# A change to a kernel

A Trainium2 kernel in raw Bass. Each change is traced through the code before it is run; then its result is given, and at the end why.

## The inputs

From the reference program:

~~~python
D_MODEL = 1024
BATCH = 1
SEQ = 256
DEPTH = 2
HEAD_DIM = 64
ROPE_THETA = 10000.0
RET_HEADS = 4
RET_DK = 64
RET_DV = 64
RET_CHUNK = 128
SWA_Q_HEADS = 6
SWA_KV_HEADS = 2
SWA_WINDOW = 128
SWA_BLOCK = 128
MLA_HEADS = 6
MLA_Q_RANK = 384
MLA_KV_RANK = 256
MLA_NOPE = 64
MLA_ROPE = 32
MLA_V = 64
MLA_BLOCK = 128
RET_W = RET_HEADS * RET_DV
SWA_W = SWA_Q_HEADS * HEAD_DIM
MLA_W = MLA_HEADS * MLA_V
D_MIX = RET_W + SWA_W + MLA_W
IN_SIZES = (
    RET_HEADS * RET_DK,
    RET_HEADS * RET_DK,
    RET_W,
    RET_W,
    SWA_Q_HEADS * HEAD_DIM,
    SWA_KV_HEADS * HEAD_DIM,
    SWA_KV_HEADS * HEAD_DIM,
    MLA_Q_RANK,
    MLA_KV_RANK,
    MLA_ROPE,
)
IN_COLS = sum(IN_SIZES)
N_EXPERTS = 16
N_GROUPS = 4
EXPERTS_PER_GROUP = N_EXPERTS // N_GROUPS
TOP_K = 2
D_EXPERT = 256
DEEPNORM_ALPHA = (2 * DEPTH) ** 0.25
DEEPNORM_BETA = (8 * DEPTH) ** -0.25
LN_EPS = 1e-5
RMS_EPS = 1e-6
NEG_INF = -1e30
DEPTH_2 = 1
N_ATTN_HEADS = 8
ATTN_WIDTH = N_ATTN_HEADS * HEAD_DIM
def setup_inputs(seed=0):
    out = dict(first_inputs(seed))
    for name, value in second_inputs(seed + 1).items():
        if name != "x":
            out[name + "_2"] = value
    return out
def setup_inputs(seed=0):
    import zlib
    import numpy as np
    out = dict(_drawn_inputs(seed))
    spreads = {}
    factors = {'ret_gn_w': 8.0,
     'swa_sinks': 8.0,
     'mla_q_norm_w': 5.343,
     'mla_kv_norm_w': 5.265,
     'norm1_g_2': 4.31,
     'conv_b_2': 6.33,
     'b_rg_2': 38.221,
     'b_ig_2': 32.626,
     'q_norm_g_2': 8.0,
     'k_norm_g_2': 8.0,
     'norm2_g_2': 9.439}
    for name, (base, spread) in spreads.items():
        noise = np.random.default_rng([zlib.crc32(name.encode()), seed]).standard_normal(out[name].shape)
        drawn = base * np.exp(spread * noise) if base else spread * noise
        out[name] = __import__('jax').numpy.asarray(drawn.astype(out[name].dtype))
    for name, factor in factors.items():
        out[name] = (out[name] * factor).astype(out[name].dtype)
    return out
~~~

## The kernel

This version passes the check below. Parts that the changes do not touch are left out, as marked.

~~~python
from contextlib import ExitStack
import numpy as np
import concourse.bass as bass
from concourse import mybir
P = 128
SEQ, D, NL = 256, 1024, 2
T = SEQ // P
KD = D // P
HD = 64
RET_H, SWA_H, SWA_KV, MLA_H = 4, 6, 2, 6
Q_RANK, KV_RANK, NOPE, ROPE_D, MLA_VD = 384, 256, 64, 32, 64
DQ = NOPE + ROPE_D
N_EXP, N_GRP, D_EXP = 16, 4, 256
PER_GRP = N_EXP // N_GRP
N_SLOT = N_GRP + 1
N_UNIT = N_SLOT * PER_GRP
# ... lines 17 to 33 left out
LAYER_JOBS = [
    ("xT0", 0), ("xT1", 1), ("xT2", 2), ("xT3", 3),
    ("lat0", 6), ("lat1", 7), ("lat2", 5),
    ("swa_v", 2), ("ret_q", 4), ("ret_k", 0), ("lat_ssq", 1),
    ("swa_q01", 3), ("swa_q2k", 2), ("ret_vg0", 4), ("ret_vg1", 0),
    ("ret_q_swap", 1), ("ret_k_swap", 3), ("mla_kr", 2),
    ("swa_s1_0", 6), ("swa_s1_1", 7), ("swa_s1_2", 5), ("swa_s0_0", 4), ("swa_s0_1", 0),
    ("mla_q0", 2), ("mla_q1", 1), ("mla_q2", 3),
    ("mla_k0", 6), ("mla_k1", 7), ("mla_k2", 5), ("mla_v0", 4), ("mla_v1", 0),
    ("mla_s1_0", 2), ("mla_s1_1", 1), ("mla_s1_2", 3), ("mla_s0_0", 6), ("mla_s0_1", 7),
    ("ret_s0", 5), ("ret_s1", 4), ("ret_s2", 0), ("ret_s3", 5),
    ("swa_pT0", 4), ("swa_pT1", 0), ("swa_pT2", 4), ("swa_pT3", 0), ("swa_pT4", 4), ("swa_pT5", 0),
    ("swa_o0", 6), ("swa_o1", 7), ("ret_o", 5), ("ret_oT", 4),
    ("mix0", 0), ("mix1", 1), ("mix2", 2), ("mix3", 3),
    ("mla_pT0", 6), ("mla_pT1", 4), ("mla_pT2", 6), ("mla_pT3", 4), ("mla_pT4", 6), ("mla_pT5", 4),
    ("mla_o0", 7), ("mla_o1", 5),
    ("x1T0", 6), ("x1T1", 7), ("x1T2", 5), ("x1T3", 4),
# ... lines 51 to 57 stand in the diff
FINAL_JOBS = [
    ("n1T0", 0), ("n1T1", 1), ("n1T2", 2), ("n1T3", 3),
    ("q0", 6), ("q1", 7), ("k0", 5), ("k1", 4),
    ("ssq0", 0), ("ssq1", 1), ("ssq2", 2), ("ssq3", 3),
    ("xl0", 0), ("z0", 6), ("z1", 7), ("z2", 5), ("z3", 4), ("xl1", 1), ("gl0", 2),
    ("sfx0", 3), ("sfx1", 0), ("sfx2", 1), ("sfx3", 2),
    ("z4", 6), ("z5", 7), ("z6", 5), ("z7", 4), ("gl1", 0),
    ("rg0", 1), ("rg1", 2), ("ig0", 3), ("ig1", 0), ("v0", 6),
    ("sfx4", 7), ("sfx5", 5), ("sfx6", 4), ("sfx7", 7), ("v1", 1),
    ("att0", 2), ("att1", 3),
    ("out0", 0), ("out1", 1), ("out2", 6), ("out3", 4),
    ("n2T0", 2), ("n2T1", 3), ("n2T2", 7), ("n2T3", 5),
    ("m0", 0), ("m1", 1), ("m2", 2), ("m3", 3),
    ("ff0", 6), ("ff1", 7),
]
UNIT_JOBS = ("lat0", "lat1", "lat2", "swa_v", "ret_q", "ret_k", "swa_q01", "swa_q2k")
UNIT_W = (256, 256, 192, 128, 256, 256, 256, 256, 256, 256)
UNITS_OF_SLOT = (4, 3, 3)
PROJ_PAIRS = (0, 512, 1536, 2048, 1024)
PROJ_JOBS = ("q0", "q1", "k0", "k1", "xl0", "xl1", "gl0", "gl1")
REPEATED = {"gu0": N_UNIT // 2, "gu1": N_UNIT // 2, "hT": N_UNIT, "sa0": 3, "sa1": 3,
# ... lines 79 to 101 stand in the diff
    front[N_UNIT - 1] = [("D", *STEPS[n][1:]) for n in (N_UNIT - 2, N_UNIT - 1)]
# ... lines 103 to 119 stand in the diff
BLOCK_KIND = {b: key for key, b in BLOCK_AT.items()}
BLOCKS = sorted(BLOCK_KIND)
def blocks_used():
    order = []
    for n in range(N_UNIT + 2):
        if n < N_UNIT and LAST_STEP[STEPS[n][1:]] == n:
            order.append(BLOCK_AT["A", *STEPS[n][1:]])
        if n >= 2 and LAST_STEP[STEPS[n - 2][1:]] == n - 2 and STEPS[n - 2][2] < PER_GRP - 1:
# ... lines 128 to 144 stand in the diff
    count, where = [0] * 8, {}
    for name, bank in jobs:
        where[name] = (bank, count[bank])
        count[bank] += REPEATED.get(name, 1)
    return where, count
def tables():
    pos = np.arange(SEQ, dtype=np.float32)
    row = np.arange(P)
    def rope_table(dim, first_row):
        half = dim // 2
        inv = (10000.0 ** (-np.arange(0, dim, 2, dtype=np.float32) / np.float32(dim))).astype(np.float32)
        ang = (pos[None, :] * inv[(row - first_row) % half][:, None]).astype(np.float32)
        sign = np.where((row - first_row) % dim < half, -1.0, 1.0)[:, None]
        return np.cos(ang.astype(np.float64)), np.sin(ang.astype(np.float64)) * sign
    def swap_table(dim):
        swap = np.zeros((P, P))
# ... lines 161 to 175 left out
    tie = np.zeros((PER_GRP, PER_GRP))
    for e in range(PER_GRP):
        tie[e, :e] = 1.0
    return {
# ... lines 180 to 190 left out
        "tie": np.broadcast_to(tie.reshape(1, -1), (P, PER_GRP * PER_GRP)),
        "ln_eps": np.full((P, 1), LN_EPS), "rms_eps": np.full((P, 1), RMS_EPS), "one": np.ones((P, 1)),
# ... lines 193 to 198 left out
    def __init__(self, eng, sem, start=0):
        self.eng, self.sem, self.start, self.n = eng, sem, start, 0
# ... lines 201 to 204 left out
def build(nc, a, out):
    ctx = ExitStack()
    with ctx:
        def sb(name, shape):
            return ctx.enter_context(nc.sbuf_tensor(name, shape, F32))
        def sem(name):
            return ctx.enter_context(nc.semaphore(name))
# ... lines 212 to 218 left out
        X = sb("X", [P, T, D])
        XT = region("XT", [P, KD, SEQ])
        LNB = sb("LNB", [P, 2, D])
        WA = region("WA", [P, 9472])
        WE = region("WE", [P, 12480])
        WB = region("WB", [P, KD * D])
        AC = region("AC", [P, 10240])
        small = sb("small", [P, 1440])
        UNIT = 2048
# ... lines 228 to 241 left out
        BH = [over(f"BH{p}", where, word, [P, UNIT]) for p, (where, word) in enumerate((
            ("AC", 0), ("AC", 2 * UNIT), ("WB", 0), ("WB", 2 * UNIT)))]
        BL = [over(f"BL{p}", where, word, [P, UNIT]) for p, (where, word) in enumerate((
            ("AC", UNIT), ("AC", 3 * UNIT), ("WB", UNIT), ("WB", 3 * UNIT)))]
        X1H, X1L = over("X1H", "AC", 0, [P, T, D]), over("X1L", "AC", UNIT, [P, T, D])
        SEL = over("SEL", "XT", 0, [P, T, N_SLOT * P])
        SELT = over("SELT", "WA", 4 * UNIT, [P, N_SLOT * SEQ])
        SMALL_W = P // 2
        XSA = over("XSA", "WA", 0, [P, 2, KD, 2 * P])
        XSB = over("XSB", "WA", 2 * UNIT, [P, 2, 2, KD, P])
        XSC = AC[:, 4 * UNIT:4 * UNIT + KD * SMALL_W].rearrange("p (k q) -> p k q", k=KD)
        Y = [over(f"Y{g}", "WA", g * UNIT, [P, 2, D]) for g in range(N_GRP)]
        YC = over("YC", "AC", 4 * UNIT, [P, 2, D // 2])
# ... lines 255 to 278 left out
        for s in range(2):
            ar = Arena(WE, s * E_SLOT)
            w_gu.append(ar.take(KD, 2 * D_EXP))
            w_dn.append(ar.take(D_EXP // P, D))
# ... lines 283 to 285 left out
        w_out = Arena(WB).take(KD, D)
# ... lines 287 to 313 left out
        conv_u, glT, rgT, igT, lruA = (ar.take(4, SEQ) for _ in range(5))
# ... lines 315 to 318 left out
        square_out = WB[:, 0:D], WA[:, 0:D]
        ln_square = WA[:, 0:D], AC[:, 0:D]
        centred = [WA[:, (1 + t) * D:(2 + t) * D] for t in range(T)], [XT[:, 4 * t:4 * t + 4, :].rearrange("p k n -> p (k n)") for t in range(T)]
# ... lines 322 to 338 left out
        gov, sg = ar.take(T, PER_GRP), ar.take(N_SLOT, PER_GRP)
# ... lines 340 to 350 left out
        tie = tb("tie").rearrange("p (a b) -> p a b", b=PER_GRP)
# ... lines 352 to 359 left out
        in_final, _ = place_jobs(FINAL_JOBS)
# ... lines 361 to 369 left out
        def read(name, l, m=0):
            bank, n = count_of(name, l)
            return psum_read[bank], n + m + 2
        def bank(name):
            return psum[(in_layer if name in in_layer else in_final)[name][0]]
# ... lines 375 to 386 left out
        blk_in = [sem(f"blk_in{s}") for s in range(N_RAW)]
        blk_high, blk_low = ([sem(f"blk_{n}{p}") for p in range(N_PAIR)] for n in ("high", "low"))
        blk_used = sem("blk_used")
        raw_free = sem("raw_free")
        x_ready = sem("x_ready")
        lat_squared, kr_turned = sem("lat_squared"), sem("kr_turned")
        rows_turned = sem("rows_turned")
        rstd_ready = sem("rstd_ready")
        ret_cos, ret_roped = sem("ret_cos"), sem("ret_roped")
        ret_gate_w, uq_turned = sem("ret_gate_w"), sem("uq_turned")
        maxed = {n: sem(f"{n}_maxed") for n in ("swa", "mla")}
        expd = {n: sem(f"{n}_expd") for n in ("swa", "mla")}
        normed = {n: sem(f"{n}_normed") for n in ("swa", "mla")}
        gn_squared, gn_var, gn_logged, gn_rooted, ret_out = (sem(n) for n in (
            "gn_squared", "gn_var", "gn_logged", "gn_rooted", "ret_out"))
        ln_mean, ln_squared, ln_centred, ln_logged, ln_rooted, x1_ready = (sem(n) for n in (
# ... lines 403 to 409 stand in the diff
        xt_high = sem("xt_high")
        hid_ready = sem("hid_ready")
        dve_moe, dve_fin, act_fin = sem("dve_moe"), sem("dve_fin"), sem("act_fin")
        proj_in = [sem(f"proj_in{s}") for s in range(2)]
        proj_high, proj_low = ([sem(f"proj_{n}{s}") for s in range(3)] for n in ("high", "low"))
        rms_rooted, rms_rows = sem("rms_rooted"), sem("rms_rows")
        qk_squared, qk_rstd_ok = sem("qk_squared"), sem("qk_rstd_ok")
        bd_zero, pad_zero, conv_done = sem("bd_zero"), sem("pad_zero"), sem("conv_done")
        consts2 = sem("consts2")
        log1pd, soft, masked_sp = sem("log1pd"), sem("soft"), sem("masked_sp")
        wexp, w_masked = sem("wexp"), sem("w_masked")
        lru_la, lru_at, lru_m2, lru_sq, gel_in, gel_t, lru_mix, sp_lam = (
            sem(n) for n in ("lru_la", "lru_at", "lru_m2", "lru_sq", "gel_in", "gel_t", "lru_mix", "sp_lam"))
        up_in, down_in = [sem(f"up_in{s}") for s in range(2)], [sem(f"down_in{s}") for s in range(2)]
        ff_used, relu_done, stored = sem("ff_used"), sem("relu_done"), sem("stored")
        def token(t):
# ... lines 426 to 433 left out
        def rounded(b, l):
            return blk_high[pair_of(b)], l * split_turns(b) + split_turn_of(b)
        def rested(b, l):
            return blk_low[pair_of(b)], l * split_turns(b) + split_turn_of(b)
        def done_with(b, l):
            kind, rank, j = BLOCK_KIND[b]
            n = LAST_STEP[rank, j]
            if kind == "B":
                return full(f"gu{n % 2}", l, n // 2)
            if b not in USED:
                jobs, m = SLOT_JOBS[STEPS[n][0]]
                return full(jobs[-1], l, m)
            return blk_used, l * len(USED) + USED.index(b) + 1
# ... lines 447 to 458 left out
        def _(sp):
            for t in range(T):
                sp.dma_start(X[:, t, :], a["x"][0, t * P:(t + 1) * P, :]).then_inc(x_in[t], 16)
            for l in range(NL):
# ... lines 463 to 492 left out
                def load_block(b):
                    kind, rank, j = BLOCK_KIND[b]
                    if b - N_RAW in BLOCKS:
                        sp.wait_ge(*(done_with if BLOCK_KIND[b - N_RAW][1] == SMALL_RANK else rested)(b - N_RAW, l))
                    e = bass.ds(group_of[rank] * PER_GRP + j, 1)
                    if kind == "D":
                        src = a["exp_w_down"][bass.ds(l, 1), e].rearrange("o e (c p) n -> p (o e c) n", p=P)
                        dst = raw[b % N_RAW].rearrange("p (c n) -> p c n", c=2)
                    else:
                        rows = slice(0, KD // 2) if kind == "A" else slice(KD // 2, KD)
# ... lines 503 to 510 left out
                for b in BLOCKS:
                    rank = BLOCK_KIND[b][1]
                    if rank not in group_of:
                        group_of[rank] = sp.value_load(ranked_group[0:1, rank:rank + 1], min_val=0, max_val=N_GRP - 1)
                    load_block(b)
            w2 = a["w_in_2"][0].rearrange("(p k) n -> p k n", k=KD)
            for p, col in enumerate(PROJ_PAIRS):
                if p < 2:
                    sp.wait_ge(*rested(BLOCK_AT["BD"[p], LAST_RANK, PER_GRP - 1], NL - 1))
# ... lines 520 to 560 left out
        def _(pool):
# ... lines 562 to 564 left out
            for l in range(NL):
# ... lines 566 to 587 left out
                for n, (src, name) in enumerate(((ret_qT, "ret_q"), (ret_kT, "ret_k"))):
# ... lines 589 to 597 left out
            with nc.allow_non_contiguous_dma(reason="small vectors"):
                for n, name in enumerate(("w_rg_2", "w_ig_2")):
# ... lines 600 to 634 left out
        def _(act):
# ... lines 636 to 646 left out
            def high_up(slot, raw):
                nc.scalar.copy(WH_up[slot], raw).then_inc(high_made[slot], 1)
            def high_down(slot, s, loaded, n):
                act.wait_ge(loaded[s], n * 16)
                nc.scalar.copy(WH_dn[slot], w_dn[s]).then_inc(high_made[slot], 1)
            act.wait_ge(raw0_in, 16)
            act.dma_start(tab[:, P:], a["tables"][:, P:]).then_inc(tab_in, 16)
            def high_proj(u):
# ... lines 655 to 657 left out
                if u < 2:
                    act.wait_ge(*(rested, done_with)[u](BLOCK_AT["D", LAST_RANK, PER_GRP - 3], NL - 1))
# ... lines 660 to 663 left out
                nc.scalar.copy(PH[u % 3][:, :, :], raw_proj(u)).then_inc(proj_high[u % 3], 1)
            def deviations(l, which):
                for t in range(T):
# ... lines 667 to 671 left out
                    nc.scalar.activation(lrs[:, t, :], lrs[:, t, :], ACT.Ln, bias=tb("ln_eps"), scale=1.0 / D).then_inc(ln_logged, 1)
                    act.wait_ge(ln_logged, n)
                    nc.scalar.activation(lrs[:, t, :], lrs[:, t, :], ACT.Exp, scale=-0.5).then_inc(ln_rooted, 1)
            def exp_and_ln():
                nc.scalar.preload_act_table_set("natural_log_exp_and_others")
            for l in range(NL):
                def high_unit(u):
                    if u == 0:
                        act.wait_ge(raw0_in, (l + 1) * 16)
                    elif u % 2 == 0 or u == 1:
                        s = u // 2 % 2
                        loads = ((1, 3, 4), (4, 11))[s][u // 4]
                        act.wait_ge(raw_in[s], l * (RAW_DMAS[s] * 16) + loads * 16)
                    if u >= 3:
                        act.wait_ge(*full(UNIT_JOBS[u - 3], l))
                    nc.scalar.copy(QH[u % 3][:, :, 0:UNIT_W[u]], raw_unit(u)).then_inc(unit_high[u % 3], 1)
# ... lines 688 to 695 stand in the diff
                    act.wait_ge(*full(f"xT{n}", l))
                    nc.scalar.copy(XTH[:, 2 * n:2 * n + 2, :], bank(f"xT{n}")[:, :]).then_inc(xt_high, 1)
                high_unit(1)
                high_unit(2)
                turn = slice(NOPE, P)
                for n, w in ((0, 512), (1, 512), (2, 256)):
                    act.wait_ge(*full(f"lat{n}", l))
                    nc.scalar.activation(lat_sq[:, 2 * n:2 * n + w // SEQ, :], bank(f"lat{n}")[:, 0:w],
                                         ACT.Square).then_inc(lat_squared, 1)
                    high_unit(3 + n)
                act.wait_ge(*full("swa_v", l))
                nc.scalar.copy(swa_v, bank("swa_v")[:, 0:T * P]).then_inc(*took("swa_v"))
                high_unit(6)
                act.wait_ge(*full("ret_q", l))
                nc.scalar.copy(ret_qT, bank("ret_q")[:, :]).then_inc(*took("ret_q"))
                high_unit(7)
                act.wait_ge(*full("ret_k", l))
                nc.scalar.copy(ret_kT, bank("ret_k")[:, :]).then_inc(*took("ret_k"))
# ... lines 714 to 716 left out
                if l == 0:
                    nc.scalar.copy(before_r[:, :], tb("before"))
                    nc.scalar.copy(ones_r[:, :], ones).then_inc(counts_in, 1)
# ... lines 720 to 730 left out
                nc.scalar.copy(swa_kT, bank("swa_q2k")[:, SEQ:2 * SEQ]).then_inc(*took("swa_q2k"))
                for t in range(T):
                    act.wait_ge(*full(f"ret_vg{t}", l))
                    nc.scalar.copy(ret_v[:, t, :], bank(f"ret_vg{t}")[:, 0:256])
                    nc.scalar.activation(ret_g[:, t, :], bank(f"ret_vg{t}")[:, 256:512], ACT.Silu).then_inc(*took(f"ret_vg{t}"))
                act.wait_ge(*full("mla_kr", l))
                nc.scalar.copy(mla_kT[turn, :, :], spread(bank("mla_kr")[turn, 0:SEQ], 1, [P - NOPE, MLA_H, SEQ])).then_inc(*took("mla_kr"))
                exp_and_ln()
                softmax_exp("swa", l, swa_p1, swa_p0, 1.0)
                for n in range(3):
                    act.wait_ge(*full(f"mla_k{n}", l))
                    nc.scalar.copy(mla_kT[0:NOPE, 2 * n:2 * n + 2, :], bank(f"mla_k{n}")[0:NOPE, :]).then_inc(*took(f"mla_k{n}"))
                for t in range(T):
                    act.wait_ge(*full(f"mla_v{t}", l))
                    nc.scalar.copy(mla_v[:, t, :], bank(f"mla_v{t}")[:, 0:MLA_H * MLA_VD]).then_inc(*took(f"mla_v{t}"))
                for h in range(0, 6, 2):
                    act.wait_ge(*full(f"swa_pT{h}", l))
                    nc.scalar.copy(swa_pT[:, h, :], bank(f"swa_pT{h}")[:, 0:3 * P]).then_inc(*took(f"swa_pT{h}"))
                act.wait_ge(*full("swa_o0", l))
                nc.scalar.copy(XT[:, 2:4, :], bank("swa_o0")[:, :]).then_inc(*took("swa_o0"))
                act.wait_ge(*full("swa_o1", l))
                nc.scalar.copy(XT[:, 4, :], bank("swa_o1")[:, 0:SEQ]).then_inc(*took("swa_o1"))
# ... lines 753 to 760 left out
                nc.scalar.copy(XT[:, 0:2, :], bank("ret_oT")[:, :]).then_inc(*took("ret_oT"))
                for h in range(0, 6, 2):
                    act.wait_ge(*full(f"mla_pT{h}", l))
                    nc.scalar.copy(mla_pT[:, h, :], bank(f"mla_pT{h}")[:, 0:3 * P]).then_inc(*took(f"mla_pT{h}"))
                act.wait_ge(*full("mla_o0", l))
                nc.scalar.copy(XT[:, 5:7, :], bank("mla_o0")[:, :]).then_inc(*took("mla_o0"))
                act.wait_ge(*full("mla_o1", l))
                nc.scalar.copy(XT[:, 7, :], bank("mla_o1")[:, 0:SEQ]).then_inc(*took("mla_o1"))
                deviations(l, 0)
                def high_rows(t):
                    act.wait_ge(x1_ready, l * T + t + 1)
                    nc.scalar.copy(X1H[:, t, :], X[:, t, :]).then_inc(rows_high, 1)
                def features_of(n):
                    act.wait_ge(*full(f"x1T{n}", l))
                    nc.scalar.copy(XT[:, 4 * (n % 2):4 * (n % 2) + 4, token(n // 2)], bank(f"x1T{n}")[:, :]).then_inc(*took(f"x1T{n}"))
                for n in range(2):
                    features_of(n)
                high_rows(0)
                features_of(2)
                high_rows(1)
                act.wait_ge(*full("router", l))
                nc.scalar.activation(sc, bank("router")[:, 0:2 * N_EXP], ACT.Exp, scale=-1.0).then_inc(*took("router"))
                def selection_T(n):
                    act.wait_ge(*full(f"selT{n}", l))
                    nc.scalar.copy(SELT[:, n * 512:(n + 1) * 512], bank(f"selT{n}")[:, :]).then_inc(*took(f"selT{n}"))
                for k in range(KD):
                    act.wait_ge(*full(f"ga{k}", l))
                    nc.scalar.copy(XSA[:, 0, k, :], bank(f"ga{k}")[:, 0:2 * P]).then_inc(gathered, 1)
# ... lines 789 to 797 stand in the diff
                def gate_of(n):
                    job, w = f"gu{n % 2}", P if STEPS[n][0] == SMALL else D_EXP
                    act.wait_ge(*full(job, l, n // 2))
                    nc.scalar.activation(hsig[n % 2][:, 0:w], bank(job)[:, 0:w], ACT.Silu).then_inc(silu_done, 1)
                def hidden_high(n):
                    act.wait_ge(*full("hT", l, n))
                    if STEPS[n][0] == SMALL:
                        nc.scalar.copy(small_hid[n % 2], bank("hT")[:, 0:P]).then_inc(*took("hT"))
                    else:
                        nc.scalar.copy(HTH[n % 2][:, :], bank("hT")[:, 0:2 * P]).then_inc(hid_high, 1)
                def slot_high(slot):
                    jobs, m = SLOT_JOBS[slot]
                    for half, job in enumerate(jobs):
                        act.wait_ge(*full(job, l, m))
                        dst = YC[:, 0, :] if slot == SMALL else Y[slot][:, 0, half * 512:(half + 1) * 512]
                        nc.scalar.copy(dst, bank(job)[:, :]).then_inc(y_high, 1)
                for n in range(N_UNIT):
                    for key in SPLIT_FRONT[n]:
                        high_block(*key)
                    gate_of(n)
                    for key in SPLIT_BEHIND[n]:
                        high_block(*key)
                    if n >= 1:
                        hidden_high(n - 1)
                    if n >= 2 and STEPS[n - 2][2] == PER_GRP - 1:
                        slot_high(STEPS[n - 2][0])
                hidden_high(N_UNIT - 1)
# ... lines 825 to 828 left out
                slot_high(STEPS[-1][0])
# ... lines 830 to 833 left out
            def rms_rows_of(n):
                for t in range(T):
                    r, half = rss[:, t:t + 1], rss_half[:, t:t + 1]
                    if n == 0:
                        act.wait_ge(x_ready, NL * T + t + 1)
                        link(nc.scalar.activation(square_out[n], X[:, t, :], ACT.Square, scale=D ** -0.5, accum_out=r))
                        link(nc.scalar.activation(r, r, ACT.Ln, bias=tb("rms_eps")))
                    else:
                        act.wait_ge(*read(f"out{2 * t}", NL))
                        link(nc.scalar.activation(square_out[n][:, 0:512], X[:, t, 0:512], ACT.Square, scale=D ** -0.5, accum_out=half))
                        link(nc.scalar.activation(half, half, ACT.Identity, bias=tb("rms_eps")))
                        act.wait_ge(*read(f"out{2 * t + 1}", NL))
                        link(nc.scalar.activation(square_out[n][:, 0:512], X[:, t, 512:D], ACT.Square, scale=D ** -0.5, accum_out=r))
# ... lines 847 to 860 left out
            for n, name in enumerate(("q0", "q1", "k0", "k1")):
# ... lines 862 to 873 left out
            def recurrent_input(n):
# ... lines 875 to 879 left out
                nc.scalar.copy(xl_pad[:, 2 * n:2 * n + 2, CONV - 1:], bank(job)[:, :].rearrange("p (a b) -> p a b", b=SEQ)
                               ).then_inc(*took(job))
            def gate_input(n):
                act.wait_ge(*full(f"gl{n}", NL))
                nc.scalar.copy(glT[:, 2 * n:2 * n + 2, :], bank(f"gl{n}")[:, :]).then_inc(*took(f"gl{n}"))
            def copy_values(t):
                act.wait_ge(*full(f"v{t}", NL))
                nc.scalar.copy(st_v[:, t, :], bank(f"v{t}")[:, :]).then_inc(*took(f"v{t}"))
            def softplus_rests(heads):
# ... lines 889 to 895 left out
                for h in heads:
                    nc.scalar.activation(stW[:, h, :], stW[:, h, :], ACT.Ln, bias=tb("one")).then_inc(log1pd, 1)
# ... lines 898 to 913 left out
            for n, (dst, b) in enumerate(((rgT, brg), (igT, big))):
# ... lines 915 to 933 left out
            for n in range(2):
                act.wait_ge(*full(f"att{n}", NL))
                nc.scalar.copy(XT[:, 2 * n:2 * n + 2, :], bank(f"att{n}")[:, :]).then_inc(*took(f"att{n}"))
# ... lines 937 to 966 left out
        def _(pe):
            def product(dst, pairs, first=True, last=True):
                for n, (lhsT, rhs) in enumerate(pairs):
                    ins = nc.tensor.matmul(dst, lhsT, rhs, start=first and n == 0, stop=last and n == len(pairs) - 1)
# ... lines 971 to 975 left out
            def split_features(slot, cols):
                parts = []
                for k in range(KD):
                    high, low = WH_up[slot][:, k, cols], WL_up[slot][:, k, cols]
                    parts += [(high, XTH[:, k, :]), (high, XTL[:, k, :]), (low, XTH[:, k, :])]
                return parts
            def split_product(dst, slot, cols, ready=None):
                parts = split_features(slot, cols)
# ... lines 984 to 988 left out
            def split_down(slot, n, s, names, l, first, last):
# ... lines 990 to 992 left out
                for c in range(2):
                    high, low = HIDH[s][:, c, token(n // 2)], HIDL[s][:, c, token(n // 2)]
                    parts += [(high, WH_dn[slot][:, c, cols]), (high, WL_dn[slot][:, c, cols]), (low, WH_dn[slot][:, c, cols])]
                ins = product(bank(names[n])[:, :], parts, first, last)
                if last:
                    ins.then_inc(*made(names[n]))
                return ins
            def keep_warm(job, l, n):
                pe.wait_ge(*free(job, l))
                for _ in range(n):
                    nc.tensor.matmul(bank(job)[:, 0:P], ident, ident, start=True, stop=True)
            def transpose_rows(prefix, src, l, ready, n_ready, spare, n_warm):
                for t in range(T):
                    keep_warm(spare, l, n_warm[t])
                    pe.wait_ge(ready, n_ready + (t + 1))
                    for n in range(4):
# ... lines 1009 to 1011 left out
                        for k in (2 * n, 2 * n + 1):
                            c = (k % 2) * SEQ + t * P
                            ins = nc.tensor.transpose(bank(name)[:, c:c + P], src[:, t, k:D:KD], ident)
# ... lines 1015 to 1031 left out
            def scores(name, kq, l):
# ... lines 1033 to 1042 left out
                for n, heads in enumerate((range(4), range(4, 6))):
# ... lines 1044 to 1053 left out
            for l in range(NL):
# ... lines 1055 to 1075 left out
                keep_warm("lat0", l, 6 if l else 20)
# ... lines 1077 to 1164 left out
                def mix_part(n, chunks, first, last):
                    cols = slice((n % 2) * 512, (n % 2 + 1) * 512)
                    return product(bank(f"mix{n}")[:, :], [(XT[:, k, token(n // 2)], w_out[:, k, cols]) for k in chunks], first, last)
# ... lines 1168 to 1192 left out
                def features_of(t):
                    pe.wait_ge(x1_ready, l * T + t + 1)
                    for n in (2 * t, 2 * t + 1):
                        job = f"x1T{n}"
                        pe.wait_ge(*free(job, l))
                        for k in range(4):
                            ins = nc.tensor.transpose(tile_of(job, k, P), X[:, t, 4 * (n % 2) + k:D:KD], ident)
                        ins.then_inc(*made(job))
                def router_part(t, half):
                    pe.wait_ge(*read(f"x1T{2 * t + half}", l))
                    return product(tile_of("router", t, N_EXP), [(XT[:, k, token(t)], router[:, k, :])
                                                                 for k in range(4 * half, 4 * half + 4)], half == 0, half == 1)
                features_of(0)
                keep_warm("router", l, 10)
                pe.wait_ge(router_in, 32)
                router_part(0, 0)
                features_of(1)
                router_part(0, 1)
# ... lines 1211 to 1217 stand in the diff
                ranks, first_tile, second_tile = bank("rank"), gsel_r[:, 0:N_GRP], gsel_r[:, N_GRP:2 * N_GRP]
                both = ranks[:, N_GRP:3 * N_GRP].rearrange("p (a b) -> p a b", a=2)
                nc.tensor.matmul(ranks[:, 0:N_GRP], before_r[:, :], first_tile, start=True, stop=True)
                nc.tensor.matmul(both, ones_r[:, :], spread(first_tile, 1, [P, 2, N_GRP]), start=True, stop=False)
                nc.tensor.matmul(ranks[:, N_GRP:2 * N_GRP], before_r[:, :], second_tile, start=False, stop=False)
                nc.tensor.matmul(ranks[:, 2 * N_GRP:3 * N_GRP], ones_r[:, :], second_tile, start=False, stop=True).then_inc(*made("rank"))
                keep_warm("ga0", l, 11)
                pe.wait_ge(rows_low, (l + 1) * T)
                pe.wait_ge(sel_made, (l + 1) * T)
                def gather(dst, k, cols):
                    return product(dst, [pair for t in range(T) for pair in (
                        (X1H[:, t, k * P:(k + 1) * P], SEL[:, t, cols]), (X1L[:, t, k * P:(k + 1) * P], SEL[:, t, cols]))])
                def selection_T(n, block, i):
                    return nc.tensor.transpose(tile_of(f"selT{n}", block, P), SEL[:, i % 2, (i // 2) * P:(i // 2 + 1) * P].bitcast(F32), ident)
                def slot_gates(g):
                    at = 2 * P + g * PER_GRP
                    return product(bank("selT2")[:, at:at + PER_GRP], [
# ... lines 1235 to 1237 left out
                for k in range(KD):
                    pe.wait_ge(*free(f"ga{k}", l))
                    gather(bank(f"ga{k}")[:, 0:2 * P], k, slice(0, 2 * P)).then_inc(*made(f"ga{k}"))
                for i in range(4):
                    ins = selection_T(0, i, i)
                ins.then_inc(*made("selT0"))
                for k in range(KD):
                    pe.wait_ge(*free(f"gb{k}", l))
                    gather(bank(f"gb{k}")[:, 0:2 * P + SMALL_W], k, slice(2 * P, 4 * P + SMALL_W)).then_inc(*made(f"gb{k}"))
                    if k < 4:
                        ins = selection_T(1, k, 4 + k)
                        if k == 3:
                            ins.then_inc(*made("selT1"))
                            pe.wait_ge(gates_ready, l + 1)
                    else:
                        ins = slot_gates(k - 4)
                for i in range(2):
                    selection_T(2, i, 8 + i)
                slot_gates(SMALL).then_inc(*made("selT2"))
                def unit_up(n):
# ... lines 1258 to 1266 stand in the diff
                            pe.wait_ge(*on_raw(b, l))
                            rows = raw[b % N_RAW].rearrange("p (k u c q) -> p k c u q", k=KD // 2, u=2, c=2)
                        else:
                            pe.wait_ge(*rested(b, l))
                            high, low = (w[pair_of(b)][:, :].rearrange("p (k n) -> p k n", k=KD // 2) for w in (BH, BL))
                        for k in range(KD // 2):
# ... lines 1273 to 1278 stand in the diff
                            else:
                                xh, xl = (XSA[:, x, kk, slot * P:(slot + 1) * P] if slot < 2 else XSB[:, slot - 2, x, kk, :]
                                          for x in range(2))
                                ins = product(bank(job)[:, :], [(xh, high[:, k, :]), (xh, low[:, k, :]), (xl, high[:, k, :])], first, end)
                        if part == 0 and last:
                            ins.then_inc(blk_used, 1)
                    ins.then_inc(*made(job))
                def hidden_T(n):
                    pe.wait_ge(*free("hT", l, n))
                    pe.wait_ge(*read(f"gu{n % 2}", l, n // 2))
                    for c in range(1 if STEPS[n][0] == SMALL else 2):
                        ins = nc.tensor.transpose(tile_of("hT", c, P), hsig[n % 2][:, c * P:(c + 1) * P], ident)
                    ins.then_inc(*made("hT"))
                def unit_down(n):
                    slot, rank, j = STEPS[n]
                    jobs, m = SLOT_JOBS[slot]
                    b, first, end = BLOCK_AT["D", rank, j], j == 0, j == PER_GRP - 1
                    pe.wait_ge(*(on_raw if slot == SMALL else rested)(b, l))
# ... lines 1297 to 1300 left out
                    if slot == SMALL:
# ... lines 1302 to 1308 left out
                    else:
                        high, low = (w[pair_of(b)][:, :].rearrange("p (c n) -> p c n", c=2) for w in (BH, BL))
                        for half, job in enumerate(jobs):
# ... lines 1312 to 1318 left out
                    if not end and LAST_STEP[rank, j] == n:
                        ins.then_inc(blk_used, 1)
                def scatter(n, slots, first=False, last=False):
                    t, half = n // 2, n % 2
                    pairs = []
                    for g in slots:
                        to = SELT[:, g * SEQ + t * P:g * SEQ + (t + 1) * P]
                        if g == SMALL:
# ... lines 1327 to 1330 left out
                    ins = product(bank(f"y{n}")[:, :], pairs, first, last)
                    if last:
                        ins.then_inc(*made(f"y{n}"))
                for n in range(N_UNIT):
# ... lines 1335 to 1341 left out
                early, late = (0, 1, SMALL, 2), (3,)
                for slot in early:
                    jobs, m = SLOT_JOBS[slot]
# ... lines 1345 to 1349 left out
                hidden_T(N_UNIT - 1)
                unit_down(N_UNIT - 2)
# ... lines 1352 to 1354 left out
                unit_down(N_UNIT - 1)
                for n in range(4):
                    if n < 2:
                        pe.wait_ge(*read(f"sa{n}", l, 2))
                    scatter(n, late, last=True)
            l = NL
            transpose_rows("n1T", xn, l, rms_rows, 0, "q0", (32, 2))
            keep_warm("q0", l, 4)
# ... lines 1363 to 1376 left out
            def gates():
                pe.wait_ge(bd_in, 64)
                pe.wait_ge(conv_done, 2)
                for n, pre in enumerate(("rg", "ig")):
# ... lines 1381 to 1392 left out
            def values(t):
                pe.wait_ge(*free(f"v{t}", l))
                for u in (8, 9):
                    unit_ready(u)
                    ins = product(tile_of(f"v{t}", u - 8), [pair for k in range(KD) for pair in (
                        (XTH[:, k, token(t)], PH[u % 3][:, k, :]), (XTH[:, k, token(t)], PL[u % 3][:, k, :]),
                        (XTL[:, k, token(t)], PH[u % 3][:, k, :]))])
                ins.then_inc(*made(f"v{t}"))
# ... lines 1401 to 1413 left out
            def out_part(n, chunks, first, last):
                ins = product(bank(f"out{n}")[:, :], [
                    ((XT if k < 4 else lruH)[:, k % 4, token(n // 2)], w_out[:, k, (n % 2) * 512:(n % 2 + 1) * 512])
                    for k in chunks], first, last)
                if last:
# ... lines 1419 to 1437 left out
            values(0)
            for h in range(ST_GROUP, ST_H):
                suffix_of(h)
            values(1)
# ... lines 1442 to 1463 left out
            keep_warm("ff0", l, 2)
# ... lines 1465 to 1470 left out
            def chunk_down(m, s, first=False, last=False):
                pe.wait_ge(low_made[2 + s], unit(m))
                pe.wait_ge(hid_ready, hidden(2 * m + s))
                for n in range(4):
                    ins = split_down(2 + s, n, s, ("m0", "m1", "m2", "m3"), l, first, last)
                if not last:
# ... lines 1477 to 1485 left out
            chunk_down(N_CHUNK // 2 - 1, 1, last=True)
        @block.vector
        def _(dve):
            v = nc.vector
            def layer_norm(l, link, which, jobs, loaded, done):
                base = l * 4 + (which - 1) * T
                def summed(t):
# ... lines 1493 to 1500 left out
                    v.tensor_scalar(minus_mean[:, t, :], row_sum[:, t, 0:1], row_sum[:, t, 1:2], -1.0 / D, ALU.add, ALU.mult
# ... lines 1502 to 1519 left out
            def softmax_scores(name, l, p1, p0, mask):
# ... lines 1521 to 1525 left out
                for n, (h0, k) in enumerate(((0, 4), (4, 2))):
# ... lines 1527 to 1559 left out
            def low_up(slot, raw, n):
                dve.wait_ge(high_made[slot], n)
                v.tensor_tensor(WL_up[slot], raw, WH_up[slot].bitcast(F32), ALU.subtract).then_inc(low_made[slot], 1)
            def low_down(slot, s, n):
                dve.wait_ge(high_made[slot], n)
                v.tensor_tensor(WL_dn[slot], w_dn[s], WH_dn[slot].bitcast(F32), ALU.subtract).then_inc(low_made[slot], 1)
# ... lines 1566 to 1576 left out
            for l in range(NL):
# ... lines 1578 to 1605 left out
                for n, (dst, job) in enumerate(((ret_qT, "ret_q_swap"), (ret_kT, "ret_k_swap"))):
# ... lines 1607 to 1641 left out
                def low_block(*key):
                    b = BLOCK_AT[key]
                    dve.wait_ge(*rounded(b, l))
                    v.tensor_tensor(BL[pair_of(b)][:, :], raw[b % N_RAW], BH[pair_of(b)][:, :].bitcast(F32), ALU.subtract
                                    ).then_inc(blk_low[pair_of(b)], 1)
# ... lines 1647 to 1650 left out
                for half in range(2):
                    at = N_GRP * P + half * SMALL_W
                    ins = v.tensor_scalar(column[:, at:at + SMALL_W], tb("place")[:, 0:SMALL_W], float(N_GRP * P), None, ALU.add)
# ... lines 1654 to 1670 left out
                def beaten_by(val, n, buf1, buf2, dst, limit=None, chosen=None):
# ... lines 1672 to 1677 left out
                    if limit is not None:
# ... lines 1679 to 1682 left out
                dve.wait_ge(*full("rank", l))
                ranks = bank("rank")[:, 0:2 * N_GRP].rearrange("p (t g) -> p t g", t=T)
                link(v.tensor_tensor(sizes, bank("rank")[:, 2 * N_GRP:3 * N_GRP], tb("lower_first"), ALU.add))
# ... lines 1686 to 1688 left out
                v.scalar_tensor_tensor(place_of, spread(first_at, 1, [P, T, N_GRP]), float(P), ranks, ALU.mult, ALU.add
                                       ).then_inc(*took("rank"))
                dve.wait_ge(*read("rank", l))
# ... lines 1692 to 1700 left out
                for k in range(KD):
                    dve.wait_ge(gathered, l * 2 * KD + k + 1)
                    v.tensor_tensor(XSA[:, 1, k, :], bank(f"ga{k}")[:, 0:2 * P], XSA[:, 0, k, :].bitcast(F32), ALU.subtract
                                    ).then_inc(*took(f"ga{k}"))
# ... lines 1705 to 1711 left out
                v.tensor_tensor(gov, gov, spread(gden, 2, [P, T, PER_GRP]), ALU.mult).then_inc(gates_ready, 1)
                for k in range(KD):
                    dve.wait_ge(gathered, l * 2 * KD + KD + k + 1)
                    v.tensor_tensor(XSB[:, :, 1, k, :], bank(f"gb{k}")[:, 0:2 * P].rearrange("p (g q) -> p g q", g=2),
                                    XSB[:, :, 0, k, :].bitcast(F32), ALU.subtract).then_inc(*took(f"gb{k}"))
                    if k == 5:
                        low_block("A", 0, 0)
                dve.wait_ge(*full("selT2", l))
                v.tensor_copy(SELT[:, SMALL * SEQ:N_SLOT * SEQ], bank("selT2")[:, 0:SEQ])
                v.tensor_copy(sg.rearrange("p g e -> p (g e)"), bank("selT2")[:, SEQ:SEQ + N_UNIT]).then_inc(*took("selT2"))
                low_block("B", 0, 0)
                def gated(n):
                    slot, _, j = STEPS[n]
                    job, w = f"gu{n % 2}", P if slot == SMALL else D_EXP
                    if n == 0:
                        dve.wait_ge(*read("selT2", l))
                    dve.wait_ge(silu_done, l * N_UNIT + n + 1)
                    h = hsig[n % 2][:, 0:w]
                    v.scalar_tensor_tensor(h, h, sg[:, slot, j:j + 1], bank(job)[:, w:2 * w], ALU.mult, ALU.mult).then_inc(*took(job))
                def hidden_low(n):
                    if STEPS[n][0] == SMALL:
                        return
                    dve.wait_ge(hid_high, l * wide_steps(N_UNIT) + wide_steps(n + 1))
                    v.tensor_tensor(HTL[n % 2][:, :], bank("hT")[:, 0:2 * P], HTH[n % 2][:, :].bitcast(F32), ALU.subtract
                                    ).then_inc(*took("hT"))
                def slot_low(slot):
                    jobs, _ = SLOT_JOBS[slot]
                    done = [s for s, _, j in STEPS if j == PER_GRP - 1]
                    n = sum(len(SLOT_JOBS[s][0]) for s in done[:done.index(slot)])
                    for half, job in enumerate(jobs):
                        dve.wait_ge(y_high, l * (2 * N_SLOT - 1) + n + half + 1)
                        y = YC[:, :, :] if slot == SMALL else Y[slot][:, :, half * 512:(half + 1) * 512]
                        v.tensor_tensor(y[:, 1, :], bank(job)[:, :], y[:, 0, :].bitcast(F32), ALU.subtract).then_inc(*took(job))
                for n in range(N_UNIT):
                    for key in SPLIT_FRONT[n]:
                        low_block(*key)
                    if n + 1 == N_UNIT:
                        dve.wait_ge(*rested(BLOCK_AT["D", LAST_RANK, PER_GRP - 1], l))
                        v.memset(marks[:, 10 + 2 * T + l:11 + 2 * T + l], 0.0).then_inc(raw_free, 1)
                    gated(n)
                    for key in SPLIT_BEHIND[n]:
                        low_block(*key)
                    if n >= 1:
                        hidden_low(n - 1)
                    if n >= 2 and STEPS[n - 2][2] == PER_GRP - 1:
                        slot_low(STEPS[n - 2][0])
                hidden_low(N_UNIT - 1)
                if l == NL - 1:
                    low_proj(0)
                    dve.wait_ge(*done_with(BLOCK_AT["B", LAST_RANK, PER_GRP - 1], l))
                    low_proj(1)
                slot_low(STEPS[-1][0])
# ... lines 1764 to 1802 left out
            for n, (dst, gain, job) in enumerate(((st_qT, qg2, "q0"), (st_qT, qg2, "q1"), (st_kT, kg2, "k0"), (st_kT, kg2, "k1"))):
# ... lines 1804 to 1896 left out
def kernel(**inputs):
# ... lines 1898 to 1901 left out
    arrays["in_tables"] = np.ascontiguousarray(np.concatenate(list(tables().values()), axis=1).astype(np.float32))
    aps = {n[3:]: nc.dram_tensor(n, v.shape, mybir.dt.from_np(v.dtype), kind="ExternalInput").ap() for n, v in arrays.items()}
    out = nc.dram_tensor("out", (1, SEQ, D), F32, kind="ExternalOutput").ap()
# ... lines 1905 to 1907 left out
~~~

## The check

Each version is built for the chip and then run in the instruction-level simulator with its race detector on. The run must end, and the outputs must be finite and agree with the reference within bounds. A version can fail by a data race, a semaphore race, a deadlock, NaN or inf, wrong values, a read of memory that it has not written, or a refusal by the build. The simulator fills memory that was never written with NaN and refuses most reads of bytes that still belong to an earlier tile. The race detector takes semaphore waits and drains, with what follows from them, as order. Queue order serves between TensorE's matmuls and transposes, except in the row-tile case below; on another engine it does not order a compute instruction's write after an earlier compute instruction's read, whatever the distance. It also counts as data races, when nothing orders them, two engines on one PSUM bank and 32-partition quadrant, reads included; two matmuls from different row tiles of one tiling mode into one bank and quadrant; and two Pool instructions in which different Q7 cores both read or both write the same 16 partitions, the cores being counted from each operand's start partition. A wait on an engine's compute instruction covers its earlier compute instructions. Most reads of SBUF or PSUM bytes last written under another tensor's name are refused, padding included.

## Change 1, to the kernel above

~~~diff
--- before.py
+++ after.py
@@ -51,7 +51,7 @@
     ("router", 0), ("rank", 1),
     ("ga0", 2), ("ga1", 3), ("ga2", 5), ("ga3", 6), ("ga4", 1), ("ga5", 2), ("ga6", 3), ("ga7", 5),
     ("gb0", 6), ("gb1", 1), ("gb2", 2), ("gb3", 3), ("gb4", 5), ("gb5", 6), ("gb6", 1), ("gb7", 2),
-    ("selT0", 7), ("selT1", 0), ("selT2", 4),
+    ("selT0", 4), ("selT1", 0), ("selT2", 7),
     ("gu0", 4), ("gu1", 0), ("hT", 1), ("sc", 5), ("sa0", 2), ("sa1", 3), ("sb0", 6), ("sb1", 7),
     ("y0", 6), ("y1", 7), ("y2", 5), ("y3", 4),
 ]
@@ -79,23 +79,20 @@
             "ff0": N_CHUNK // 2, "ff1": N_CHUNK // 2}
 N_PAIR, N_RAW = 4, 6
 SMALL = N_SLOT - 1
-STEPS = ([(slot, rank, j) for j in range(PER_GRP) for slot, rank in ((0, 0), (1, 0), (SMALL, 3))]
+STEPS = ([(slot, rank, j) for j in range(PER_GRP) for slot, rank in ((SMALL, 3), (0, 0), (1, 0))]
          + [(slot, rank, j) for slot, rank in ((2, 1), (3, 2)) for j in range(PER_GRP)])
 LAST_STEP = {(rank, j): n for n, (_, rank, j) in enumerate(STEPS)}
 LAST_RANK = STEPS[-1][1]
 SLOT_JOBS = {0: (("sa0", "sa1"), 0), 1: (("sb0", "sb1"), 0), SMALL: (("sc",), 0), 2: (("sa0", "sa1"), 1), 3: (("sa0", "sa1"), 2)}
 SMALL_RANK = 3
-FIRST_BLOCK = FIRST_SPLIT = 2
+FIRST_BLOCK = 2
 def split_schedule():
     front, behind = {n: [] for n in range(-1, N_UNIT)}, {n: [] for n in range(N_UNIT)}
-    front[-1], behind[0] = [("A", 0, 0), ("B", 0, 0)], [("D", 0, 0)]
-    for j in range(1, PER_GRP):
+    for j in range(PER_GRP):
         front[3 * j - 1] = [("A", 0, j), ("B", 0, j)]
-        if j < PER_GRP - 1:
-            behind[3 * j - 1] = [("D", 0, j)]
+        behind[3 * j + 1] = [("D", 0, j)]
     one = 3 * PER_GRP
-    front[one - 2], behind[one - 2], front[one - 1] = [("A", 1, 0)], [("D", 0, PER_GRP - 1)], [("B", 1, 0)]
-    for n in range(one, N_UNIT - 1):
+    for n in range(one - 1, N_UNIT - 1):
         front[n] = [(kind, *STEPS[n + 1][1:]) for kind in "AB"]
         if n > one:
             behind[n] = [("D", *STEPS[n - 1][1:])]
@@ -103,17 +100,12 @@
     return front, behind
 SPLIT_FRONT, SPLIT_BEHIND = split_schedule()
 def expert_blocks():
-    order = list(SPLIT_FRONT[-1])
-    for n in range(N_UNIT):
-        order += SPLIT_FRONT[n]
-        j = (n + 1) // 3
-        if n == 3 * PER_GRP - 1:
-            order += [("D", SMALL_RANK, PER_GRP - 1)]
-        last = n + 1 == 3 * (PER_GRP - 1)
-        order += [] if last else SPLIT_BEHIND[n]
-        if n == 0 or n < 3 * PER_GRP - 1 and n % 3 == 2:
-            order += [("D", SMALL_RANK, j - 1)] if j else []
-            order += [("A", SMALL_RANK, j), ("B", SMALL_RANK, j)]
+    order = []
+    for j in range(PER_GRP):
+        for kind in "ABD":
+            order += [(kind, SMALL_RANK, j), (kind, 0, j)]
+    for n in range(3 * PER_GRP - 1, N_UNIT):
+        order += SPLIT_FRONT[n] + SPLIT_BEHIND[n]
     assert len(set(order)) == len(order) == 3 * N_EXP, len(order)
     return {key: FIRST_BLOCK + i for i, key in enumerate(order)}
 BLOCK_AT = expert_blocks()
@@ -128,17 +120,34 @@
             order.append(BLOCK_AT["D", *STEPS[n - 2][1:]])
     return order
 USED = blocks_used()
-SPLIT_AT = {b: FIRST_SPLIT + i for i, b in enumerate(b for b in BLOCKS if BLOCK_KIND[b][1] != SMALL_RANK)}
+SPLITS = [BLOCK_AT[key] for n in range(-1, N_UNIT) for key in SPLIT_FRONT[n] + SPLIT_BEHIND.get(n, [])]
+LAST_IN_WB = "D", LAST_RANK, PER_GRP - 3
+def pair_turns():
+    held, turns = [None] * N_PAIR, {}
+    count = [0] * N_PAIR
+    def last_use(b):
+        if b is None:
+            return -1, 0
+        kind, rank, j = BLOCK_KIND[b]
+        n = LAST_STEP[rank, j]
+        return (n + 2, 2) if kind == "D" else (n, "AB".index(kind))
+    for b in SPLITS:
+        p = min((2, 3) if BLOCK_KIND[b] == LAST_IN_WB else (2, 3, 0, 1), key=lambda p: last_use(held[p]))
+        count[p] += 1
+        turns[b] = p, count[p], held[p]
+        held[p] = b
+    return turns, count
+PAIR_TURN, PAIR_TURNS = pair_turns()
 def turn_of(b):
     return sum(1 for c in BLOCKS if c % N_RAW == b % N_RAW and c <= b)
 def raw_turns(b):
     return sum(1 for c in BLOCKS if c % N_RAW == b % N_RAW)
 def split_turn_of(b):
-    return sum(1 for c in SPLIT_AT.values() if c % N_PAIR == SPLIT_AT[b] % N_PAIR and c <= SPLIT_AT[b])
+    return PAIR_TURN[b][1]
 def split_turns(b):
-    return sum(1 for c in SPLIT_AT.values() if c % N_PAIR == SPLIT_AT[b] % N_PAIR)
+    return PAIR_TURNS[pair_of(b)]
 def pair_of(b):
-    return SPLIT_AT[b] % N_PAIR
+    return PAIR_TURN[b][0]
 def wide_steps(n):
     return sum(1 for slot, _, _ in STEPS[:n] if slot != SMALL)
 def place_jobs(jobs):
@@ -403,7 +412,7 @@
             "ln_mean", "ln_squared", "ln_centred", "ln_logged", "ln_rooted", "x1_ready"))
         rows_high, rows_low, gsel_ready, sel_made, gates_ready, order_ready = (sem(n) for n in (
             "rows_high", "rows_low", "gsel_ready", "sel_made", "gates_ready", "order_ready"))
-        counts_in = sem("counts_in")
+        counts_in, small_gathered = sem("counts_in"), sem("small_gathered")
         gathered, silu_done, hid_high, y_high = (sem(n) for n in ("gathered", "silu_done", "hid_high", "y_high"))
         dve_link = sem("dve_link")
         high_made, low_made = ([sem(f"{n}_made{s}") for s in range(4)] for n in ("high", "low"))
@@ -688,8 +697,9 @@
                 def high_block(*key):
                     b = BLOCK_AT[key]
                     act.wait_ge(*on_raw(b, l))
-                    if split_turn_of(b) > 1:
-                        act.wait_ge(*done_with(next(c for c in SPLIT_AT if SPLIT_AT[c] == SPLIT_AT[b] - N_PAIR), l))
+                    _, _, was = PAIR_TURN[b]
+                    if was is not None:
+                        act.wait_ge(*done_with(was, l))
                     nc.scalar.copy(BH[pair_of(b)][:, :], raw[b % N_RAW]).then_inc(blk_high[pair_of(b)], 1)
                 high_unit(0)
                 for n in range(4):
@@ -789,9 +799,9 @@
                 selection_T(0)
                 for k in range(KD):
                     act.wait_ge(*full(f"gb{k}", l))
-                    nc.scalar.copy(XSC[:, k, :], bank(f"gb{k}")[:, 2 * P:2 * P + SMALL_W])
+                    nc.scalar.copy(XSC[:, k, :], bank(f"gb{k}")[:, 2 * P:2 * P + SMALL_W]).then_inc(small_gathered, 1)
                     nc.scalar.copy(XSB[:, :, 0, k, :], bank(f"gb{k}")[:, 0:2 * P].rearrange("p (g q) -> p g q", g=2)).then_inc(gathered, 1)
-                    if k == 3:
+                    if k == 4:
                         high_block("A", 0, 0)
                 selection_T(1)
                 high_block("B", 0, 0)
@@ -1211,7 +1221,7 @@
                 for half in range(2):
                     ins = router_part(1, half)
                 ins.then_inc(*made("router"))
-                keep_warm("rank", l, 12)
+                keep_warm("rank", l, 6)
                 pe.wait_ge(*free("rank", l))
                 pe.wait_ge(gsel_ready, l + 1)
                 pe.wait_ge(counts_in, 1)
@@ -1258,9 +1268,9 @@
                     slot, rank, j = STEPS[n]
                     job, last = f"gu{n % 2}", LAST_STEP[rank, j] == n
                     pe.wait_ge(*free(job, l, n // 2))
-                    if n in (0, 2):
+                    if n in (1, 3 * PER_GRP):
                         for k in range(KD):
-                            pe.wait_ge(*read(f"g{'ab'[n // 2]}{k}", l))
+                            pe.wait_ge(*read(f"{'ga' if n == 1 else 'gb'}{k}", l))
                     for part, kind in enumerate("AB"):
                         b = BLOCK_AT[kind, rank, j]
                         if slot == SMALL:
@@ -1273,6 +1283,8 @@
                             kk = 4 * part + k
                             first, end = kk == 0, kk == KD - 1
                             if slot == SMALL:
+                                if n == 0:
+                                    pe.wait_ge(small_gathered, l * KD + kk + 1)
                                 for c in range(2):
                                     ins = nc.tensor.matmul(bank(job)[c * HD:(c + 1) * HD, 0:2 * P], XSC[:, kk, :], rows[:, k, c],
                                                            start=first, stop=end)
~~~

### Trace

1. The hunks in order.
 - Jobs: selT0 moves from bank 7 to 4, selT2 from 4 to 7.
 - `STEPS`: small goes first (n=0,3,6,9), slot 0 at 1,4,7,10, slot 1 at 2,5,8,11. Split schedule and `expert_blocks` are rewritten.
 - `pair_turns` replaces the fixed modulo for BH/BL pairs.
 - A semaphore `small_gathered` is added.
 - `high_block` waits on the held block. `XSC` copies gain an increment. A00 is split after k=4.
 - Warm-up falls from 12 to 6.
 - `unit_up` waits move to n=1 and n=12, with `small_gathered` at n=0.

2. Block order. Each j gives A3j, A0j, B3j, B0j, D3j, D0j, so 24 blocks at 2..25. Fronts and behinds 11..19 give 24 more: 16 A/B, 6 D, then D22 and D23. The assertion sees 48. Index mod 6 keeps each kind on one raw slot for the first 24 blocks: A3 on 2, A0 on 3, B3 on 4, B0 on 5, D3 on 0, D0 on 1. The tail from A11 at 28 to D23 at 49 is as before, so the projection waits on B23 and D23 name the same raw slots.

3. Can SP loads and PE steps wait on each other? Block 8 (A31) waits for A30, `blk_used` 1, from `unit_up(0)`. Block 10 waits for gu0. Block 12 (D31) waits for D30: `USED` begins A30, A00, D30, so count 3. A01 and B01 (9, 11) precede 12, so front[2] is not blocked. D01 (13) is needed at behind[4]. Later, 20 (A33) needs `unit_up(6)` before 21 (A03) for front[8]. At the end of the stretch, 24 (D33) needs D32 used, and 30 (A12) needs `full("sc")` before front[13]. Each is an earlier step's work. The PE loop body is left out; `blocks_used` gives up(n) before down(n-2), which the printed increments match.

4. `pair_turns` by hand. A00→2, B00→3, D00→0, A01→1. B01 takes 2 over A00 (2,0), D01 takes 3 over B00, A02 takes 0 over D00, B02 takes 1 over A01. D02→2, A03→3, B03→0, D03→1. A10→2, B10→3, A11→0, B11→2, A12→3, B12→0, D10→2, A13→1, B13→3, D11→0. A20→2, B20→1, D12→3, A21→0, B21→2, D13→1, A22→3, B22→0, D20→2, A23→1, B23→3. D21 is restricted to 2 or 3 and takes 2 over D20. D22→0, D23→1. Turns are 9, 8, 10, 9, sum 36, and `split_turns` returns that pair's own total, so `l * split_turns(b)` is exact.

5. Does ACT ever wait for a matmul that needs ACT to go on? At front[2], B01 waits `done_with(A00)`, raised in `unit_up(2)` part 0. That unit needs gu0 free (gated(0), already past) and A00/B00 rested. The same shape recurs: B02 on up(5), B03 on up(8), B10 on up(11), B11 on up(12), B12 on up(13), B13 on up(14), B20 on up(15), B21 on up(16), B22 on up(17), B23 on up(18), D23 on up(19). For up(19), gu1 needs gated(17), and A23/B23 were split at front[18]. A13 over D03 waits full sb1, from down(11) at n=13, before front[14]. D21 over D20 waits down(16), whose hidden halves are made at ACT/DVE step 17. No loop forms.

6. Do pairs overwrite live bytes? BH0 is AC 0..2047, X1H's bytes, and BL0 is X1L's. The first writer is D00 at `behind[1]`, after `gate_of(1)` waited for gu1. The gathers are earlier matmuls, and the Trainium skill states that matmuls start and complete in program order. Pair 1 (AC 4096..8191) ends below `XSC` at 8192. `YC` at AC 8192..9215 covers `XSC`, but is written after full sc, from down(9), which follows the last small up(9).

7. The WB ends have swapped: D21 now sits in pair 2 and B23 in pair 3. Is anything keyed to the old halves? `high_proj(1)` waits `done_with(D21)`, raised by down(17) after up(19), which covers both WB pairs. DVE's `low_proj(1)` waits only for B23 in print, yet it must subtract a high part that ACT makes behind D21; the body is left out. The next layer's w_out load is left out too, as is the region of PH[0].

8. Bank move. selT0 in bank 4 follows x1T3, and PE waits `read(f"x1T{2 * t + half}")` at t=1, half=1. selT2 in bank 7 follows x1T1, awaited at t=0, half=1. gu0 follows selT0 in bank 4, so `free("gu0")` waits for ACT's copy. sb1 follows selT2 in bank 7. `place_jobs` recounts both banks, and each count's readers are separated by PE's waits.

9. Lost ordering: gu0's free wait formerly covered DVE's copy of selT2 into SELT and sg. gated(0) waits `read("selT2")` itself before reading sg. The scatter reads SELT far later; `hidden_T(0)` waits `read("gu0")`, an increment on a DVE compute instruction behind the copies, and a wait on it covers that engine's earlier compute instructions. Closed there.

10. Small first. `unit_up(0)` reads `XSC[:, kk, :]` after `small_gathered >= l*8+kk+1`; the increment sits on ACT's own copy of that k. Eight per layer, values 1..8 and 9..16. It no longer waits for XSB. Slot 0 at n=1 waits every ga read; slot 1 at n=2 is covered by it. XSB's first reader is n=12, which waits every gb read. ACT's high writes are covered because DVE waited `gathered`.

11. Early splits: ACT does A00 after gb4 and DVE subtracts at k=5, behind gathered 6, so no crossing. B00 follows selT1 on ACT and selT2 on DVE. PE makes both before `unit_up(1)`.

12. Per-step buffers. hT is consumed by ACT alone on small steps and by DVE on wide ones; `wide_steps` recounts. HTH[0] written for n=2 is rewritten at n=4 after hidden_T(4), behind down(2). `y_high` order is small, 0, 1, 2, 3 on ACT, and `slot_low` derives its base from the same `STEPS`: 0, 1, 3, 5, 7. Y0 covers XSA words but is written at n=12, after up(11). XSB slot 2 is finished at up(15) before Y2.

13. Weighing: no certain or schedule-dependent fault stands in the printed lines. The riskiest access is the reuse of pair 2/3 in WB after the swap, closed for the projection by `done_with` on D21, with the w_out reload unseen. Next is `XSC` at n=0, closed by `pe.wait_ge(small_gathered, l * KD + kk + 1)`. The forecast is a pass.

Verdict before the run: it passes the check (chance of passing: 80 in 100).

### Result

The version passed the check. It also gave the right result on a Trainium2 chip.

## Why change 1 passed

A near version read memory that it had not written, or went out of bounds:

~~~text
RuntimeError: Attempt to read data for sbuf tensor X1H_79 (id: 45) accessed memory that's potentially conflicting with
  - BH0_71 (line 225, 
~~~

From that version to this one:

~~~diff
--- before.py
+++ after.py
@@ -122,4 +122,5 @@
 USED = blocks_used()
 SPLITS = [BLOCK_AT[key] for n in range(-1, N_UNIT) for key in SPLIT_FRONT[n] + SPLIT_BEHIND.get(n, [])]
+LAST_IN_WB = "D", LAST_RANK, PER_GRP - 3
 def pair_turns():
     held, turns = [None] * N_PAIR, {}
@@ -132,5 +133,5 @@
         return (n + 2, 2) if kind == "D" else (n, "AB".index(kind))
     for b in SPLITS:
-        p = min(range(N_PAIR), key=lambda p: last_use(held[p]))
+        p = min((2, 3) if BLOCK_KIND[b] == LAST_IN_WB else (2, 3, 0, 1), key=lambda p: last_use(held[p]))
         count[p] += 1
         turns[b] = p, count[p], held[p]
~~~

The tightest place is the first reuse of AC. `X1H` and `BH[0]` both start at AC word 0 and hold 2048 words. ACT splits `high_block("A", 0, 0)` at `k == 4`, when gb4 is the last gather known to be full, so PE may still read `X1H` for gb5 to gb7.

All four pairs start unheld, so `min` returns its first candidate. With `(2, 3, 0, 1)`, A00 goes to pair 2 and B00 to pair 3, both in WB. Pair 0 first receives D00, at `behind[1]`. By then ACT has run `gate_of(1)`, whose `act.wait_ge(*full(job, l, n // 2))` needs gu1. PE issues `unit_up(1)` after every gather, and the Trainium skill has matmuls start and complete in program order.

The near version used `range(N_PAIR)`, which sends A00 to pair 0. Its message shows a read of `X1H_79` meeting bytes of `BH0_71`; the read is likely a gather after gb4. The deciding rule is in the check: most reads of bytes last written under another tensor's name are refused. The overlay and the pair choice are in the code. The near version on a chip: not run.

The trace in hindsight. Step 6 decided it, with step 4: D00, not A00, is the first writer of pair 0, and it comes behind gu1. Recounting step 4 gives the same assignment and 9, 8, 10, 9 turns.

Step 11 is false in one number: "behind gathered 6". At k=5 DVE waits for `l * 2 * KD + KD + k + 1`, which is 14 in layer 0; the order still holds.

Step 13 ranked the WB reuse as riskiest, while the near version broke at the `X1H` overlap that step 6 had closed.

Step 3 leaned on the unprinted PE loop. Step 7 left `low_proj(1)`, the w_out load and the place of `PH[0]` open; the pass settles them for the check and the chip run.

To carry over. When a change picks buffers dynamically or splits earlier into overlaid memory, find which block first lands in each buffer and check that the last reader of the other name is ordered before that write.
